# A change to a kernel

A Trainium2 kernel in Tile. Each change is traced through the code before it is run; then its result is given, and at the end why.

## The inputs

From the reference program:

~~~python
D_MODEL = 1024
BATCH = 1
SEQ = 512
DEPTH = 1
MEM_LEN = 256
HEAD_DIM = 64
N_MIXERS = 4
MIX_W = 256
Q_BLOCK = 128
NSA_HEADS = 4
NSA_KV_HEADS = 2
NSA_GROUP = NSA_HEADS // NSA_KV_HEADS
CMP_LEN = 32
CMP_STRIDE = 16
CMP_HID = 256
SEL_BLOCK = 64
SEL_TOPK = 8
WINDOW = 512
FORCE_SCORE = 1e4
SB_HEADS = 4
RNN_W = 256
RNN_BLOCKS = 4
RNN_BW = RNN_W // RNN_BLOCKS
CONV_W = 4
LRU_C = 8.0
MLA_HEADS = 4
MLA_Q_RANK = 192
MLA_KV_RANK = 128
MLA_NOPE = 64
MLA_ROPE = 32
MLA_V = 64
ROPE_THETA = 10000.0
X_HEADS = 4
X_HEAD_DIM = 128
N_GROUPS = 4
EXPERTS_PER_GROUP = 8
N_EXPERTS = N_GROUPS * EXPERTS_PER_GROUP
TOPK_IN_GROUP = 2
D_EXPERT = 512
EXPERT_CHUNK = 256
DN_ALPHA = (2.0 * DEPTH) ** 0.25
DN_BETA = (8.0 * DEPTH) ** -0.25
LN_EPS = 1e-5
RMS_EPS = 1e-6
IN_OFFSETS = tuple(int(o) for o in np.concatenate([[0], np.cumsum(IN_SPLITS)[:-1]]))
N_IN = sum(IN_SPLITS)
kernel_name = 'hybrid_nsa_sb_rglru_mla_hmoe_deepnorm'
~~~

The reference program's inputs, by name, type and shape:

~~~text
x: float32 [1, 512, 1024]
mem: float32 [1, 256, 1024]
w_in: float32 [1, 1024, 6764]
nsa_cmp_pos: float32 [1, 2, 32, 64]
nsa_cmp_w1: float32 [1, 2, 2048, 256]
nsa_cmp_w2: float32 [1, 2, 256, 64]
rnn_conv_w: float32 [1, 4, 256]
rnn_conv_b: float32 [1, 256]
rnn_ga_w: float32 [1, 4, 64, 64]
rnn_ga_b: float32 [1, 256]
rnn_gx_w: float32 [1, 4, 64, 64]
rnn_gx_b: float32 [1, 256]
rnn_lambda: float32 [1, 256]
mla_q_norm: float32 [1, 192]
mla_kv_norm: float32 [1, 128]
mla_w_uq: float32 [1, 192, 384]
mla_w_ukv: float32 [1, 128, 512]
w_branch: float32 [1, 4, 256, 1024]
w_out: float32 [1, 1024, 1024]
ln1_g: float32 [1, 1024]
ln1_b: float32 [1, 1024]
x_wq: float32 [1, 1024, 512]
x_wkv: float32 [1, 1024, 1024]
x_wo: float32 [1, 512, 1024]
ln2_g: float32 [1, 1024]
ln2_b: float32 [1, 1024]
moe_rg_w: float32 [1, 1024, 4]
moe_rg_b: float32 [1, 4]
moe_re_w: float32 [1, 1024, 32]
moe_re_b: float32 [1, 32]
moe_w_gu: float32 [1, 32, 1024, 1024]
moe_w_down: float32 [1, 32, 512, 1024]
ln3_g: float32 [1, 1024]
ln3_b: float32 [1, 1024]
~~~

## The kernel

This version passes the check below. Parts that the changes do not touch are left out, as marked.

~~~python
from contextlib import ExitStack
import numpy as np
import concourse.bass as bass
import concourse.bacc as bacc
import concourse.tile as tile
from concourse import mybir
from concourse.ap import dram_disjoint_views
from concourse.bass_utils import run_bass_kernel_spmd
F32 = mybir.dt.float32
F32R = mybir.dt.float32r
BF16 = mybir.dt.bfloat16
F16 = mybir.dt.float16
I32 = mybir.dt.int32
U32 = mybir.dt.uint32
AF = mybir.ActivationFunctionType
ALU = mybir.AluOpType
AX = mybir.AxisListType
PSUM = bass.MemoryType.PSUM
S = 512
D = 1024
NT = 4
NK = 8
E = 32
ALPHA = 2.0 ** 0.25
NEG = -1.0e30
SLOT = 64
SPAN = (0, 1), (0, 1, 2), (1, 2, 3), (2, 3)
RW = 40
IN_BUFS = 23
S_BUFS = 8
SW = 520
BR_BUFS = 4
_W = (256, 128, 128, 128, 128, 128, 128, 12, 256, 256, 256, 256, 256, 192, 128, 32, 4096)
_O = np.concatenate([[0], np.cumsum(_W)[:-1]]).astype(int)
(O_AQ, O_AKC, O_AVC, O_AKS, O_AVS, O_AKW, O_AVW, O_AG, O_BQ, O_BK, O_BV, O_CX, O_CG, O_DCQ, O_DCKV,
 O_DKR, O_MG) = [int(o) for o in _O]
N_IN = int(sum(_W))
T_KC, T_VC, T_Q0, T_Q1, T_KS, T_KW, T_MIX, T_BQ0, T_BQ1, T_BK0, T_BK1, T_CKV, T_CQ, T_X0, T_X1, T_G0, T_G1 = range(17)
def _r(a, n):
    return np.arange(a, a + n)
_TILES = [
    _r(O_AKC, 128), _r(O_AVC, 128), _r(O_AQ, 128), _r(O_AQ + 128, 128), _r(O_AKS, 128), _r(O_AKW, 128),
    np.concatenate([_r(O_DCQ + 128, 64), _r(O_DKR, 32), _r(O_AG, 12), np.full(20, N_IN)]),
    _r(O_BQ, 128), _r(O_BQ + 128, 128), _r(O_BK, 128), _r(O_BK + 128, 128),
    _r(O_DCKV, 128), _r(O_DCQ, 128),
    _r(O_CX, 128), _r(O_CX + 128, 128), _r(O_CG, 128), _r(O_CG + 128, 128),
]
_C_IDENT = 0
_C_ALIBI = 128
_C_CAUSAL = _C_ALIBI + 512
_C_SB1 = _C_CAUSAL + 512
_C_SB0 = _C_SB1 + 128
_C_END = _C_SB0 + 128
_C_CMP = _C_END
_C_ROPE = _C_CMP + 512
_C_PERM = _C_ROPE + 512
_C_ALL = _C_PERM + 128
_M_IOTA = 0
_M_IDX = 0
_M_GRP = 256
_M_SLOT = _M_GRP + 32
_M_LIM = _M_SLOT + 16
_M_END = _M_LIM + 8
_M_TRI = _M_END
_M_ALL = _M_TRI + 128
_P_CONVW = 0
_P_CONVB = 8
_P_GAB = 10
_P_GXB = 12
_P_LAM = 14
_P_QN = 16
_P_KVN = 18
_P_POS = 19
_P_W2 = 51
_P_END = _P_W2 + 256
def _constants():
    f = np.float32
    c = np.zeros((128, _C_ALL), f)
    p = np.arange(128)[:, None]
    j = np.arange(512)[None, :] - 384
    c[:, _C_IDENT:_C_IDENT + 128] = np.eye(128, dtype=f)
    c[:, _C_ALIBI:_C_ALIBI + 512] = np.where(j <= p, -0.25 * (p - j) * 8.0, NEG * 8.0)
    c[:, _C_CAUSAL:_C_CAUSAL + 512] = np.where(j <= p, 0.0, NEG * 8.0)
    k = np.arange(128)[None, :]
    c[:, _C_SB1:_C_SB1 + 128] = (k >= p)
    c[:, _C_SB0:_C_SB0 + 128] = (k < p)
    cb = np.full((128, 4, 4, 32), NEG * 8.0)
    blk = np.arange(31) * 16 + 31
    for q in range(4):
        for h in range(4):
            dist = (128 * q + p) - blk[None, :]
            cb[:, q, h, :31] = np.where(dist >= 0, -0.25 * dist * 8.0, NEG * 8.0)
    c[:, _C_CMP:_C_CMP + 512] = cb.reshape(128, 512)
    inv = np.power(f(10000.0), -np.arange(0, 32, 2, dtype=f) / f(32))
    ang = np.arange(512, dtype=f)[:, None] * inv[None, :]
    co, si = np.cos(ang).T, np.sin(ang).T
    c[64:80, _C_ROPE:_C_ROPE + 512] = co
    c[80:96, _C_ROPE:_C_ROPE + 512] = co
    c[96:112, _C_ROPE:_C_ROPE + 512] = -si
    c[112:128, _C_ROPE:_C_ROPE + 512] = si
    for i in range(32):
        c[64 + (i + 16) % 32, _C_PERM + 96 + i] = 1.0
    m = np.zeros((128, _M_ALL), f)
    m[:, _M_IOTA:_M_IOTA + 256] = np.arange(256)[None, :]
    m[:, _M_TRI:_M_TRI + 128] = (p < k)
    m[:, _M_GRP:_M_GRP + 32] = np.arange(32)[None, :] // 8
    m[:, _M_SLOT:_M_SLOT + 16] = p + 128 * np.arange(16)[None, :]
    m[:, _M_LIM:_M_LIM + 4] = (1.0, 1.0, -1.0, -1.0)
    m[:, _M_LIM + 4:_M_LIM + 8] = (-1.5, -2.5, 0.5, 1.5)
    return c, m
def _ktiles(w, n):
    k, c = w.shape
    return np.ascontiguousarray(w.reshape(k // 128, 128, c // n, n).transpose(2, 1, 0, 3))
def _prep(inp):
    g = {n: np.asarray(v) for n, v in inp.items()}
    f = np.float32
    a = {}
    a["cst"], a["mcst"] = _constants()
    x = g["x"][0]
    a["x"] = np.ascontiguousarray(x)
    a["xT"] = np.ascontiguousarray(x.T).reshape(8, 128, 512)
    w = np.concatenate([g["w_in"][0], np.zeros((D, 1), f)], 1)
    a["winf"] = np.stack([_ktiles(w[:, t], 128)[0].reshape(128, 1024) for t in _TILES])
    wv = w[:, np.concatenate([_r(O_AVS, 128), _r(O_AVW, 128), _r(O_BV, 256)])]
    a["wv"] = np.ascontiguousarray(wv.reshape(4, 2, 128, 512).transpose(0, 2, 1, 3)).reshape(4, 128, 1024)
    a["wing"] = _ktiles(g["w_in"][0][:, O_MG:], 128).reshape(32, 128, 1024)
    wb = g["w_branch"][0].reshape(4, 2, 128, 2, 4, 128)
    a["wbr"] = np.ascontiguousarray(wb.transpose(0, 3, 2, 4, 1, 5)).reshape(8, 128, 1024)
    wo = g["w_out"][0].reshape(4, 2, 128, 2, 512)
    a["wout"] = np.ascontiguousarray(wo.transpose(3, 0, 2, 1, 4)).reshape(8, 128, 1024)
    a["wq"] = _ktiles(g["x_wq"][0], 128).reshape(4, 128, 1024)
    a["wk"] = _ktiles(g["x_wkv"][0][:, :512], 128).reshape(4, 128, 1024)
    v = g["x_wkv"][0][:, 512:].reshape(4, 2, 128, 512)
    a["wxv"] = np.ascontiguousarray(v.transpose(0, 2, 1, 3)).reshape(4, 128, 1024)
    mt = g["mem"][0].T.reshape(2, 4, 128, 256)
    a["memT"] = np.ascontiguousarray(mt.transpose(0, 2, 1, 3)).reshape(2, 128, 1024)
    a["wxo"] = np.ascontiguousarray(g["x_wo"][0]).reshape(4, 128, 1024)
    for n in ("ln1", "ln2", "ln3"):
        a[n] = np.stack([g[n + "_g"][0], g[n + "_b"][0]])
    rw = np.concatenate([g["moe_rg_w"][0], np.zeros((D, 4), f), g["moe_re_w"][0]], 1)
    a["rw"] = np.ascontiguousarray(rw.reshape(8, 128, RW).transpose(1, 0, 2)).reshape(128, 8 * RW)
    a["gbt"] = np.concatenate([g[n][0].reshape(8, 128) for n in ("ln2_g", "ln2_b", "ln3_g", "ln3_b")]).T.copy()
    a["rb"] = np.concatenate([g["moe_rg_b"][0], np.full(4, -3.0e38, f), g["moe_re_b"][0]])[None, :]
    gu = g["moe_w_gu"][0].reshape(E, 4, 2, 128, 1024)
    a["gu"] = np.ascontiguousarray(gu.transpose(0, 1, 3, 2, 4)).reshape(E, 4, 128, 2048)
    dn = g["moe_w_down"][0].reshape(E, 4, 128, 2, 2, 256)
    a["dn"] = np.ascontiguousarray(dn.transpose(0, 3, 2, 4, 1, 5)).reshape(E, 2, 128, 2048)
    a["w1"] = np.ascontiguousarray(g["nsa_cmp_w1"][0].reshape(2, 4, 4, 128, 256).transpose(1, 0, 3, 2, 4)).reshape(8, 128, 1024)
    p = np.zeros((128, _P_END), f)
    p[:, _P_CONVW:_P_CONVW + 8] = g["rnn_conv_w"][0].reshape(4, 2, 128).transpose(2, 1, 0).reshape(128, 8)
    for o, n in ((_P_CONVB, "rnn_conv_b"), (_P_GAB, "rnn_ga_b"), (_P_GXB, "rnn_gx_b"), (_P_LAM, "rnn_lambda")):
        p[:, o:o + 2] = g[n][0].reshape(2, 128).T
    qn = g["mla_q_norm"][0]
    p[:, _P_QN] = qn[:128]
    p[:64, _P_QN + 1] = qn[128:]
    p[:, _P_KVN] = g["mla_kv_norm"][0]
    p[:, _P_POS:_P_POS + 32] = g["nsa_cmp_pos"][0].reshape(2, 16, 128).transpose(2, 0, 1).reshape(128, 32)
    w = np.zeros((128, 2, 2, 128), f)
    for o, n in enumerate(("rnn_ga_w", "rnn_gx_w")):
        for i in range(4):
            t, s = divmod(i, 2)
            w[64 * s:64 * s + 64, o, t, 64 * s:64 * s + 64] = g[n][0][i]
    w2 = np.zeros((128, 3, 512), f)
    uq = g["mla_w_uq"][0].reshape(192, 4, 96)
    uq = np.concatenate([uq, uq[:, :, 80:96], uq[:, :, 64:80]], 2).reshape(192, 512)
    w2[:, 0] = uq[:128]
    w2[:64, 1] = uq[128:]
    ukv = g["mla_w_ukv"][0].reshape(128, 4, 128)
    w2[:, 2, :256] = ukv[:, :, :64].reshape(128, 256)
    w2[:, 2, 256:] = ukv[:, :, 64:].reshape(128, 256)
    a["wsm"] = np.stack([w2[:, :2].reshape(128, 1024),
                         np.concatenate([w2[:, 2], w.reshape(128, 512)], 1)])
    p[:, _P_W2:_P_W2 + 256] = g["nsa_cmp_w2"][0].reshape(2, 2, 128, 64).transpose(2, 0, 1, 3).reshape(128, 256)
    a["prm"] = p
    return a
def f32(ap):
    return ap.bitcast(F32)
class K:
    def __init__(self, tc, a, dbg=None):
        self.tc, self.nc, self.a, self.dbg = tc, tc.nc, a, dbg or {}
        self.n = 0
    def t(self, pool, shape, dt=F32, tag=None, bufs=None):
        self.n += 1
        kw = {} if bufs is None else {"bufs": bufs}
        return pool.tile(shape, dt, tag=tag, name=f"{tag}_{self.n}", **kw)
    def pool(self, st, name, bufs=1, **kw):
        return st.enter_context(self.tc.tile_pool(name=name, bufs=bufs, **kw))
    def dump(self, name, ap):
        if name in self.dbg:
            self.nc.sync.dma_start(self.dbg[name], ap)
    def raw(self, src, wp=None):
        t = self.t(wp or self.wp, [128, 1024], F32, "raw", 3)
        self.nc.sync.dma_start(t, src)
        return t
    def split(self, h, l, src):
        self.nc.scalar.activation(h, src, AF.Copy)
        self.nc.vector.tensor_tensor(l, src, f32(h), op=ALU.subtract)
    def wsplit(self, src, pool=False, r=None, wp=None):
        r = self.raw(src, wp) if r is None else r
        h = self.t(wp or self.wp, [128, 1024], F32R, "wh", 2 if wp is None else 3)
        l = self.t(wp or self.wp, [128, 1024], F32R, "wl", 2 if wp is None else 3)
        self.nc.scalar.activation(h, r, AF.Copy)
        (self.nc.gpsimd if pool else self.nc.vector).tensor_tensor(l, r, f32(h), op=ALU.subtract)
        return h, l
    def recip(self, t):
        for i in range(0, t.shape[1], 128):
            self.nc.vector.reciprocal(t[:, i:i + 128], t[:, i:i + 128])
    def mm(self, out, lhsT, rhs, start, stop):
        self.nc.tensor.matmul(out, lhsT, rhs, start=start, stop=stop, skip_group_check=True)
    def mm3(self, out, pairs, start=True, stop=True):
        n = len(pairs)
        for s in range(3):
            for i, (lh, ll, rh, rl) in enumerate(pairs):
                self.mm(out, ll if s == 2 else lh, rl if s == 1 else rh, start and s == 0 and i == 0,
                        stop and s == 2 and i == n - 1)
    def build(self):
        with ExitStack() as st:
            self.base = self.pool(st, "base")
            self.ident = self.t(self.base, [128, 128], F32, "ident")
            self.wp = self.pool(st, "wp")
            self.front()
            self.right = self.pool(st, "right", side="right")
            self.engines = {e.engine for e in (self.nc.tensor, self.nc.vector, self.nc.scalar)}
            with ExitStack() as order:
                self.mid(st, order)
                self.moe(st, order)
    def front(self):
        nc, a = self.nc, self.a
        with ExitStack() as st:
            cp = self.pool(st, "fconst")
            ip = self.pool(st, "fin")
            fp = self.pool(st, "fwork")
            ps = self.pool(st, "fps", space=PSUM)
# ... lines 234 to 277 left out
    def cc(self, o, n):
        return self.cst[:, o - 128:o - 128 + n]
    def pp(self, o, n=1):
        return self.prm[:, o:o + n]
# ... lines 282 to 286 left out
        def weight(i, half):
            r, h, l = [z[:, 512 * half:512 * half + 512] for z in w[i]]
            nc.sync.dma_start(r, a["winf"][(T_KC, T_VC)[i]][:, 512 * half:512 * half + 512])
            nc.scalar.activation(h, r, AF.Copy)
            (nc.gpsimd if i else nc.vector).tensor_tensor(l, r, f32(h), op=ALU.subtract)
        def column(k):
            r = self.t(self.ip, [128, 512], F32, "in", IN_BUFS)
            nc.sync.dma_start(r, a["xT"][k])
            self.split(self.XH[:, k, :], self.XL[:, k, :], r)
# ... lines 296 to 306 left out
    def first_proj(self, w):
        ps = [self.t(self.ps, [128, 512], F32, "mm", 3) for _ in range(2)]
        for i in range(2):
            for k in range(NK):
                _, h, l = [z[:, 128 * k:128 * k + 128] for z in w[i]]
                for s, (x, y) in enumerate(((h, self.XH), (h, self.XL), (l, self.XH))):
                    self.mm(ps[i], x, y[:, k, :], k == 0 and s == 0, k == NK - 1 and s == 2)
        return ps
    def proj(self, t, r=None):
        h, l = self.wsplit(self.a["winf"][t], r=r)
        ps = self.t(self.ps, [128, 512], F32, "mm", 3)
        self.mm3(ps, [(h[:, 128 * k:128 * k + 128], l[:, 128 * k:128 * k + 128], self.XH[:, k, :], self.XL[:, k, :])
                      for k in range(NK)])
        return ps
    def copy_out(self, ps, tag=None, bufs=None):
        t = self.t(self.ip, [128, 512], F32, tag, bufs) if tag else self.t(self.fp, [128, SW], F32, "S", S_BUFS)[:, :512]
        self.nc.scalar.activation(t, ps, AF.Copy)
        return t
    def stack_q(self, ps, scales=(1.0, 1.0)):
        nc = self.nc
        out = []
        for i in range(2):
            own, oth = slice(64 * i, 64 * i + 64), slice(64 - 64 * i, 128 - 64 * i)
            s = self.t(self.ip, [128, 512], F32R, "in", IN_BUFS)
            nc.scalar.activation(s[own], ps[own], AF.Copy, scale=scales[i])
            nc.vector.scalar_tensor_tensor(s[oth], ps[own], scales[i], f32(s[own]), op0=ALU.mult, op1=ALU.subtract)
            out.append(s)
        return out
# ... lines 335 to 347 left out
    def nsa_gates(self):
        nc = self.nc
        p = self.t(self.ps, [128, 512], F32, "t", 2)
        for q in range(NT):
            nc.tensor.transpose(p[:, 128 * q:128 * q + 128], self.tmix[:, 128 * q:128 * q + 128], self.ident)
        g = self.t(self.cp, [128, 4, 12], F32, "g12")
        nc.scalar.activation(g, p.rearrange("p (q c) -> p q c", c=128)[:, :, 96:108], AF.Tanh, scale=0.5)
        nc.vector.tensor_scalar(g, g, 0.5, 0.5, op0=ALU.mult, op1=ALU.add)
        self.g12 = g
# ... lines 357 to 369 left out
    def gelu2(self, x, n):
        nc = self.nc
        s = self.stile()[:, :n]
        nc.scalar.activation(s, x, AF.Square)
        nc.vector.tensor_scalar(s, s, 0.044715, 1.0, op0=ALU.mult, op1=ALU.add)
        nc.vector.tensor_tensor(s, s, x, op=ALU.mult)
        nc.scalar.activation(s, s, AF.Tanh, scale=float(np.sqrt(2.0 / np.pi)))
        nc.vector.scalar_tensor_tensor(s, s, 1.0, x, op0=ALU.add, op1=ALU.mult)
        return s
    def stile(self):
        return self.t(self.fp, [128, SW], F32, "S", S_BUFS)
# ... lines 381 to 404 left out
    def compress_hidden(self, c):
        ph = self.chid
        r = [[], []]
        for j in range(2):
            for i in range(2):
                t = self.t(self.ip, [128, 512], F32, "in", IN_BUFS)
                self.nc.sync.dma_start(t, self.a["w1"][2 * c + i][:, 512 * j:512 * j + 512])
                r[i].append(t)
        for j in range(4):
            for i in range(2):
                self.mm(ph[64 * i:64 * i + 64, 0:256], self.cw[i][c // 2][:, 4 * (c % 2) + j].rearrange("p g c -> p (g c)"),
                        r[i][j // 2][:, 256 * (j % 2):256 * (j % 2) + 256], c == 0 and j == 0, c == 3 and j == 3)
    def compress(self):
        nc, fp = self.nc, self.fp
# ... lines 419 to 495 left out
        tiles = []
# ... lines 497 to 513 left out
    def score64(self, qs, kh, kl):
        def f(q):
            n = max(256, 128 * (q + 1))
            ps = self.t(self.ps, [128, 512], F32, "s", 2)
            for i, k in enumerate((kh, kl)):
                self.mm(ps[:, :n], qs[:, 128 * q:128 * q + 128], k[:, :n], i == 0, i == 1)
            return ps
        return f
    def pv_pair(self, o, pairs, value, start, stop):
        for n, kt in enumerate((2, 3, 1, 0)):
            for i in (1, 0):
                self.mm(o[64 * i:64 * i + 64, 128 * kt:512], value(i, kt), pairs[i][kt][1], start and n == 0, stop and n == NT - 1)
    def branch(self, o):
        h = self.t(self.fp, [128, 512], F32R, "brh", BR_BUFS)
        l = self.t(self.fp, [128, 512], F32R, "brl", BR_BUFS)
        self.split(h, l, o)
        return h, l
# ... lines 531 to 543 left out
    def sb_proj(self):
        qs = self.stack_q(self.proj(T_BQ0)) + self.stack_q(self.proj(T_BQ1))
        ks = self.stack_k(self.proj(T_BK0)) + self.stack_k(self.proj(T_BK1))
        return qs, ks
# ... lines 548 to 669 left out
                def score(q, qh=qh, ql=ql, kh=khs[h], kl=kls[h]):
                    n = max(256, 128 * (q + 1))
                    sp = self.t(ps, [128, 512], F32, "s", 2)
                    tk = slice(128 * q, 128 * q + 128)
                    self.mm3(sp[:, :n], [(qh[0:96, tk], ql[0:96, tk], kh[0:96, :n], kl[0:96, :n])])
                    return sp
# ... lines 676 to 785 left out
    def mixed(self, mix):
        nc = self.nc
        self.XH = self.t(self.base, [128, 8, 512], F32R, "XH")
        self.XL = self.t(self.base, [128, 8, 512], F32R, "XL")
        for d in range(8):
            nc.scalar.activation(self.XH[:, d, :], mix[d], AF.Copy, scale=0.5)
            nc.vector.scalar_tensor_tensor(self.XL[:, d, :], mix[d], 0.5, f32(self.XH[:, d, :]), op0=ALU.mult, op1=ALU.subtract)
    def load_ln(self, pool, name, tag=None, bufs=None, queue=None):
        src = self.a[name]
        out = []
        for i in range(2):
            t = self.t(pool, [128, 1024], F32, tag[i] if tag else f"ln{i}", bufs)
            (queue or self.nc.gpsimd).dma_start(t, bass.AP(tensor=src.tensor, offset=src.offset + 1024 * i, ap=[[0, 128], [1, 1024]]))
            out.append(t)
        return out
    def residual(self, stat, q, ch, p, scale):
        z = self.xt[q][:, 512 * ch:512 * ch + 512]
        self.nc.vector.scalar_tensor_tensor(z, z, scale, p, op0=ALU.mult, op1=ALU.add, accum_out=stat[:, ch:ch + 1])
    def norm_whole(self, z, stat, scr):
        nc = self.nc
        c = lambda i: stat[:, i:i + 1]
        nc.vector.tensor_scalar(c(2), c(0), c(1), -1.0 / D, op0=ALU.add, op1=ALU.mult)
        nc.scalar.activation(scr, z, AF.Square, bias=c(2), accum_out=c(3))
        nc.vector.tensor_scalar(c(4), c(3), 1.0 / D, 1e-5, op0=ALU.mult, op1=ALU.add)
        nc.gpsimd.tensor_tensor(c(5), c(4), self.mhalf, op=ALU.pow)
    def norm_square(self, stat, q, ch, scr):
        c = lambda i: stat[:, i:i + 1]
        if ch == 0:
            self.nc.vector.tensor_scalar(c(8), c(0), -2.0 / D ** 1.5, None, op0=ALU.mult)
        cs = slice(512 * ch, 512 * ch + 512)
        self.nc.scalar.activation(scr, self.xt[q][:, cs], AF.Square, scale=D ** -0.5, bias=c(8), accum_out=c(3 + ch))
    def norm_stats(self, stat):
        nc = self.nc
        c = lambda i: stat[:, i:i + 1]
        nc.vector.tensor_tensor(c(9), c(1), c(0), op=ALU.subtract)
        nc.vector.tensor_scalar(c(2), c(0), c(1), -1.0 / D, op0=ALU.add, op1=ALU.mult)
        nc.vector.tensor_scalar(c(7), c(9), -1.0 / D ** 2, None, op0=ALU.mult)
        nc.vector.tensor_scalar(c(7), c(9), c(7), 1e-5, op0=ALU.mult, op1=ALU.add)
    def norm_rstd(self, stat):
        nc = self.nc
        c = lambda i: stat[:, i:i + 1]
        nc.vector.scalar_tensor_tensor(c(3), c(3), c(7), c(4), op0=ALU.add, op1=ALU.add)
        nc.gpsimd.tensor_tensor(c(5), c(3), self.mhalf, op=ALU.pow)
        nc.gpsimd.tensor_tensor(c(6), c(2), c(5), op=ALU.mult)
    def norm_apply(self, z, stat, gb):
        nc = self.nc
        c = lambda i: stat[:, i:i + 1]
        for h in range(2):
            cs = slice(512 * h, 512 * h + 512)
            nc.vector.scalar_tensor_tensor(z[:, cs], z[:, cs], c(2), gb[0][:, cs], op0=ALU.add, op1=ALU.mult)
            nc.vector.scalar_tensor_tensor(z[:, cs], z[:, cs], c(5), gb[1][:, cs], op0=ALU.mult, op1=ALU.add)
    def gains(self, ps, ch, src=None):
        src = self.gba if src is None else src
        out = []
        for i in range(2):
            p = self.t(ps, [128, 512], F32, "s", 2)
            for k in range(4):
                r = NK * i + 4 * ch + k
                self.mm(p[:, 128 * k:128 * k + 128], src[:, r:r + 1].to_broadcast([128, 128]), self.ident, True, True)
            out.append(p)
        return out
    def rejoin(self, qs):
        for q in qs:
            self.xt[q] = self.t(self.right, [128, 1024], F32, f"xt{q}", 1)
            self.nc.gpsimd.indirect_dma_start(out=self.xt[q], out_offset=None, in_=self.zd[:, :],
                                              in_offset=bass.IndirectOffsetOnAxis(ap=self.idx[:, q:q + 1], axis=0))
    def respread(self, qs):
        if qs[0] == 0:
            self.XH, self.XL = [[self.t(self.wp, [128, 1024], F32R, tag, 2) for _ in range(2)] for tag in ("wh", "wl")]
        elif qs[0] == 2:
            base = self.t(self.base, [128, 4, 1024], F32R, "XH")
            self.XH += [base[:, 0, :], base[:, 2, :]]
            self.XL += [base[:, 1, :], base[:, 3, :]]
        for q in qs:
            self.nc.scalar.activation(self.XH[q], self.xt[q], AF.Copy)
            self.nc.vector.tensor_tensor(self.XL[q], self.xt[q], f32(self.XH[q]), op=ALU.subtract)
    def regain(self, ch, gb, qs):
        for q in qs:
            z = self.xt[q][:, 512 * ch:512 * ch + 512]
            self.nc.vector.tensor_tensor(z, z, gb[0], op=ALU.mult)
            self.nc.vector.tensor_tensor(z, z, gb[1], op=ALU.add)
    def mid(self, outer, order):
# ... lines 868 to 880 left out
        with ExitStack() as st:
# ... lines 882 to 891 left out
            XH, XL = self.XH, self.XL
            with ExitStack() as sw:
                pre = self.pool(sw, "pre", side="right")
                def product(acc, w, kk, q):
                    tk, (h, l) = slice(128 * q, 128 * q + 128), w
                    self.mm3(acc, [(XH[:, 2 * kk + i, tk], XL[:, 2 * kk + i, tk], h[:, 512 * i:512 * i + 512],
                                    l[:, 512 * i:512 * i + 512]) for i in range(2)], start=kk == 0, stop=kk == 3)
                def chunk(j):
                    return self.wsplit(a["wout"][j], wp=pre if 3 <= j < 7 else None)
# ... lines 901 to 940 left out
            TH = self.t(self.base, [128, 8, 512], F32R, "XH")
            TL = self.t(self.base, [128, 8, 512], F32R, "XL")
# ... lines 943 to 970 left out
            def run(g):
                for _ in g:
                    pass
            qs = []
            def project(f):
                h, l = ws[f]
                p = self.t(ps, [128, 512], F32, "acc", 4)
                for s in range(3):
                    for k in range(NK):
                        self.mm(p, (l if s == 2 else h)[:, 128 * k:128 * k + 128], (TL if s == 1 else TH)[:, k, :],
                                s == 0 and k == 0, s == 2 and k == NK - 1)
                        if s == 1 and k == 3:
                            yield
                qh, ql = [self.t(mp, [128, 512], F32R, t, 3) for t in ("qh", "ql")] if f else qhl
                self.split(qh, ql, p)
                qs.append((qh, ql))
            probs = {}
            raws = {}
            def score(f):
                products(f)
                soften(f)
# ... lines 992 to 1035 left out
            def attend(f):
                po = self.t(ps, [128, 512], F32, "acc", 4)
                for m in range(2):
                    self.mm(po, vm[:, m, 128 * f:128 * f + 128], probs[f][m], m == 0, m == 1)
                self.split(oh[:, f, :], ol[:, f, :], po[:, :384])
                self.split(oh3[:, f, :], ol3[:, f, :], po[:, 384:])
            acc, wide = {}, []
            def widen(k, pool):
                if k < 2:
                    h = self.t(self.wp, [128, 1024], F32R, "wh", 2)
                    l = self.t(self.wp, [128, 1024], F32R, "wl", 2)
                else:
                    h, l = base[:, 2 * k - 4, :], base[:, 2 * k - 3, :]
                nc.scalar.activation(h, raw[k], AF.Copy)
                (nc.gpsimd if pool else nc.vector).tensor_tensor(l, raw[k], f32(h), op=ALU.subtract)
                wide.append((h, l))
            def out(q, ch, ks, tag="acc"):
                cs = slice(512 * ch, 512 * ch + 512)
                tk, oq = (slice(0, 128), (oh3, ol3)) if q == 3 else (slice(128 * q, 128 * q + 128), (oh, ol))
                if (q, ch) not in acc:
                    acc[q, ch] = self.t(ps, [128, 512], F32, tag, 4 if tag == "acc" else 2)
                for k in ks:
                    h, l = wide[k]
                    for s in range(3):
                        self.mm(acc[q, ch], oq[s == 2][:, k, tk], (l if s == 1 else h)[:, cs],
                                k == 0 and s == 0, k == 3 and s == 2)
            run(project(0))
            ws.append(self.wsplit(a["wq"][2]))
# ... lines 1064 to 1103 left out
            def rest(q, ch):
                self.residual(stat[q], q, ch, acc[q, ch], ALPHA)
                square(q, ch)
            def square(q, ch):
                self.norm_square(stat[q], q, ch, self.t(mq, [128, 1024], BF16, "sq")[:, :512])
                if ch == 1:
                    self.norm_stats(stat[q])
            def turn_z(q, ch):
                if ch == 0:
                    zT[q] = self.t(mq, [128, 8, 128], F32, "zT", 2)
                p = self.t(ps, [128, 512], F32, "t", 2)
                for k in range(4):
                    kk = 4 * ch + k
                    nc.tensor.transpose(p[:, 128 * k:128 * k + 128], self.xt[q][:, 128 * kk:128 * kk + 128], self.ident)
                nc.scalar.activation(zT[q][:, 4 * ch:4 * ch + 4, :], p.rearrange("p (k c) -> p k c", c=128), AF.Copy)
            def logits(q, ks=range(NK)):
                if q not in pls:
                    pls[q] = pls[q - 1][:, 256:512] if q % 2 else self.t(ps, [128, 512], F32, "s", 2)
                for k in ks:
                    self.mm(pls[q][:, :RW], zT[q][:, k, :], rw[:, k, :], k == 0, k == NK - 1)
            def spread(q):
                z = self.xt[q]
                nc.scalar.activation(z, z, AF.Identity, scale=stat[q][:, 5:6], bias=stat[q][:, 6:7])
                nc.scalar.dma_start(self.zd[128 * q:128 * q + 128, :], z)
                nc.scalar.activation(self.XH[q], z, AF.Copy)
            def lower(q):
                nc.vector.tensor_tensor(self.XL[q], self.xt[q], f32(self.XH[q]), op=ALU.subtract)
            def pick(q):
                return self.route(mq, q, pls[q][:, :RW], rb, stat[q])
            def choose(*g, n=99):
                while g and n:
                    g = [r for r in g if next(r, self) is None]
                    n -= 1
            hot = {}
            def mark(q):
                yield from self.place(mq, q, pls[q][:, 128:128 + E])
                hot[q] = yield from self.onehot_steps(q, self.sid[q], 256)
# ... lines 1141 to 1145 left out
            def layer(k):
                for t in late:
                    out(*t, [k])
# ... lines 1149 to 1228 left out
    def records(self, pool, tag):
        self.rec = self.t(pool, [128, NT, 8], F32, tag)
        self.eidx = [self.rec[:, q, 0:2] for q in range(NT)]
        self.rk = [self.rec[:, q, 2:4] for q in range(NT)]
        self.w = self.rec[:, :, 4:6]
# ... lines 1234 to 1254 left out
    def parts(self, src, t, r):
        nc = self.nc
        nc.vector.tensor_copy(t[:, 0], src)
        for i in (1, 2):
            nc.vector.tensor_tensor(r, r if i == 2 else src, t[:, i - 1], op=ALU.subtract)
            nc.vector.tensor_copy(t[:, i], r)
        return t
# ... lines 1262 to 1278 left out
    def sort_records(self, ps):
        p = self.t(ps, [128, 512], F32, "s", 2)
        for t in range(NT):
            for q in range(NT):
                self.mm(p[:, 24 * t:24 * t + 24].rearrange("p (i c) -> p i c", c=8), self.perm[q][:, 128 * t:128 * t + 128],
                        self.rec3[:, :, q], q == 0, q == NT - 1)
        return p
# ... lines 1286 to 1383 left out
    def count(self, mp, ps):
        nc = self.nc
        p = self.t(ps, [128, 512], F32, "s", 2)
        self.mm(p[:, 0:NT], self.tri[:, 128:129].to_broadcast([128, 128]), self.bad, True, True)
        more = self.t(mp, [128, 2], F32, "more")
        nc.vector.tensor_reduce(more[:, 0:1], p[:, 0:NT], axis=AX.X, op=ALU.max)
        nc.vector.tensor_scalar(more[:, 1:2], more[:, 0:1], 0.0, float(S), op0=ALU.is_gt, op1=ALU.mult)
        nc.vector.tensor_tensor(more[:, 0:1], self.most, more[:, 1:2], op=ALU.add)
        nc.vector.tensor_copy(self.cnt, more[:, 0:1])
# ... lines 1393 to 1409 left out
    def slot_rows(self, mp, p):
        nc = self.nc
        span = SPAN[p // 4]
        cs = slice(128 * span[0], 128 * span[-1] + 128)
        c = self.mc[:, _M_SLOT + p:_M_SLOT + p + 1]
        ohT = self.t(mp, [128, 512], F32R, "ohT", 2)
        ws = self.t(mp, [128, 3], F32, "ws", 3)
        nc.vector.tensor_scalar(ohT[:, cs], self.rows[0][:, cs], c, None, op0=ALU.is_equal)
        nc.vector.scalar_tensor_tensor(ohT[:, cs], self.rows[1][:, cs], c, f32(ohT[:, cs]), op0=ALU.is_equal, op1=ALU.add)
        for j in range(2):
            e = self.t(self.m0, [128, 512], F32, "wt", 2)
            nc.vector.scalar_tensor_tensor(e[:, cs], self.rows[j][:, cs], c, self.rows[2 + j][:, cs], op0=ALU.is_equal, op1=ALU.mult, accum_out=ws[:, j:j + 1])
        nc.vector.tensor_tensor(ws[:, 2:3], ws[:, 0:1], ws[:, 1:2], op=ALU.add)
        return ohT, ws[:, 2:3]
    def onehot_steps(self, q, rel, n):
        nc = self.nc
        oh = self.t(self.m0, [128, 256], F32R, f"oh{q}", 1)[:, :n]
        io = self.mc[:, _M_IOTA:_M_IOTA + n]
        t = self.t(self.m0, [128, 512], F32, "wt", 2)[:, :256][:, :n]
        nc.vector.tensor_scalar(t, io, rel[:, 0:1], None, op0=ALU.is_equal)
        yield
        nc.vector.scalar_tensor_tensor(oh, io, rel[:, 1:2], t, op0=ALU.is_equal, op1=ALU.add)
        return oh
    def onehots(self, rel, n, tiles=range(NT)):
        steps = [self.onehot_steps(q, rel[q], n) for q in tiles]
        out = []
        for i in range(0, len(steps), 2):
            for g in steps[i:i + 2]:
                next(g)
            out += [self.last(g) for g in steps[i:i + 2]]
        return dict(zip(tiles, out))
    def last(self, g):
        try:
            while True:
                next(g)
        except StopIteration as e:
            return e.value
    def weigh(self, rel, n):
        nc = self.nc
        io = self.mc[:, _M_IOTA:_M_IOTA + n]
        wo = [self.t(self.m0, [128, 256], F32, f"oh{q}", 1)[:, :n] for q in range(NT)]
        for q in range(NT):
            t = [self.t(self.m0, [128, 512], F32, "wt", 2)[:, :256][:, :n] for _ in range(2)]
            for j in range(2):
                nc.vector.tensor_scalar(t[j], io, rel[q][:, j:j + 1], self.w[:, q, j:j + 1], op0=ALU.is_equal, op1=ALU.mult)
            nc.vector.tensor_tensor(wo[q], t[0], t[1], op=ALU.add)
        return wo
    def collect(self, oh, q, bs, blocks=None, first=0, final=NT - 1, parts=(0, 1)):
        for b in bs:
            p = (blocks or self.blocks)[b]
            for i in range(2):
                d = 2 * b + i
                for j in parts:
                    xs = (self.XH, self.XL)[j]
                    self.mm(p[:, i, :oh.shape[1]], xs[q][:, 128 * d:128 * d + 128], oh, q == first and i == 0 and j == 0, q == final and j == 1)
    def deliver(self, p, b, dst):
        for k, t in enumerate(dst):
            w = t.shape[2]
            for d in (2 * b, 2 * b + 1):
                self.nc.scalar.activation(t[:, d, :], p[:, d - 2 * b, w * k:w * k + w], AF.Identity,
                                          scale=self.gbt[:, d:d + 1], bias=self.gbt[:, NK + d:NK + d + 1])
    def gather(self, ps, oh, dst, work=iter(())):
        for b in range(4):
            p = self.t(ps, [128, 2, 256], F32, "acc", 4)
            for q in oh:
                self.collect(oh[q], q, [b], {b: p}, min(oh), max(oh))
            self.deliver(p, b, dst)
            next(work, None)
            next(work, None)
    def slots(self, mp, ps, wo, cols):
        nc = self.nc
        n = cols.stop - cols.start
        pt = self.t(ps, [128, 512], F32, "s", 2)
        for q in range(NT):
            nc.tensor.transpose(pt[:n, 128 * q:128 * q + 128], wo[q][:, cols], self.ident)
        ohT = self.t(mp, [128, 512], F32R, "ohT", 2)
        ws = self.t(mp, [128, 1], F32, "ws", 3)
        nc.scalar.activation(ohT[:n], pt[:n], AF.Copy, accum_out=ws[:n])
        nc.vector.tensor_scalar(ohT[:n], pt[:n], 0.0, None, op0=ALU.not_equal)
        return ohT, ws
    def combine(self, ps, rows, ohT, yh, yl, tiles=range(NT), wide=False, sums={}):
        for i in range(2 * len(tiles)):
            ch, q = i // len(tiles), tiles[i % len(tiles)]
            cs = slice(512 * ch, 512 * ch + 512)
            p = self.t(ps, [128, 512], F32, "acc", 4) if wide == 2 or wide and i % 4 > 1 else self.t(ps, [128, 512], F32, "s", 2)
            self.mm(p, ohT[:rows, 128 * q:128 * q + 128], yh[:rows, cs], True, False)
            self.mm(p, ohT[:rows, 128 * q:128 * q + 128], yl[:rows, cs], False, True)
            z = self.xt[q][:, cs]
            kw = {"accum_out": sums[q][:, ch:ch + 1]} if q in sums else {}
            self.nc.vector.scalar_tensor_tensor(z, z, 1.0, p, op0=ALU.mult, op1=ALU.add, **kw)
            yield
    def halves(self, mp):
        t = self.t(mp, [128, 1024], F32, "hh", 1)
        return t[:, :512], t[:, 512:]
    def load(self, u, slot):
        src, (lo, hi, whole) = self.src[u], slot
        self.got[u], self.slot[u] = (lo, hi), slot
        if whole is not None and u not in self.apart:
            self.nc.sync.dma_start(whole, src)
        else:
# ... lines 1510 to 1517 left out
    def pair(self, t):
        return t[:, 0:1024], t[:, 1024:2048], t
    def load_first(self):
# ... lines 1521 to 1525 left out
        self.got, self.slot, self.eaten, self.later = {}, {}, set(), []
        n = len(self.src)
        self.apart = {n - 2, n - 1}
        self.in_ring = [j for j in range(n) if j not in self.once and j not in self.again.values()]
        for j in self.in_ring[:len(self.homes)]:
            self.load(j, self.homes[self.ci]())
# ... lines 1532 to 1534 left out
    def eat(self, *us):
        self.eaten.update(us)
        size = len(self.homes)
        while self.ci < len(self.in_ring) and self.in_ring[self.ci - size] in self.eaten:
            self.load(self.in_ring[self.ci], self.homes[self.ci % size]())
            self.ci += 1
        for u in us:
            if u in self.again:
                self.load(self.again[u], self.slot[u])
    def hidden(self, pg, xg, p, k):
        us = [12 * p + 2 * (k // 2) + i for i in range(2)]
        for ch in range(2):
            for i in (1, 0):
                self.mm(pg[ch][64 * i:64 * i + 64], xg[:, k, 64 * i:64 * i + 64],
                        self.got[us[i]][k % 2][:, 512 * ch:512 * ch + 512], k == 0, k == NK - 1)
        if k % 2:
            self.eat(*us)
    def activate(self, mp, pg):
        h, hT = self.halves(mp)
        with self.tc.high_priority():
            self.nc.scalar.activation(h, pg[0], AF.Silu)
            self.nc.vector.tensor_tensor(h, h, pg[1], op=ALU.mult)
        return h, hT
    def turn(self, ps, h, hT):
        pt = self.t(ps, [128, 512], F32, "t", 2)
        with self.tc.high_priority():
            for k in range(4):
                self.nc.tensor.transpose(pt[:, 128 * k:128 * k + 128], h[:, 128 * k:128 * k + 128], self.ident)
            self.nc.scalar.activation(hT, pt, AF.Copy)
    def down(self, ps, hT, p):
        py = [self.t(ps, [128, 512], F32, "t", 2) for _ in range(2)]
        quarters = [y[:, 256 * i:256 * i + 256] for y in py for i in range(2)]
        for c in range(4):
            self.down_quarter(quarters, hT, p, c, (1, 0))
        return py
    def down_quarter(self, py, hT, p, c, experts):
        us = [12 * p + 8 + 2 * (c // 2) + i for i in range(2)]
        for k in range(4):
            for i in experts:
                self.mm(py[c][64 * i:64 * i + 64], hT[:, 128 * k + 64 * i:128 * k + 64 * i + 64],
                        self.got[us[i]][c % 2][:, 256 * k:256 * k + 256], k == 0, k == 3)
        if c % 2:
            self.eat(*[us[i] for i in experts])
    def scaled(self, py, ws):
        nc = self.nc
        yh = self.t(self.m2, [128, 1024], F32R, "yh", 1)
        yl = self.t(self.m2, [128, 1024], F32R, "yl", 1)
        for ch in range(2):
            cs = slice(512 * ch, 512 * ch + 512)
            nc.scalar.activation(yh[:, cs], py[ch], AF.Copy, scale=ws)
            nc.vector.scalar_tensor_tensor(yl[:, cs], py[ch], ws, f32(yh[:, cs]), op0=ALU.mult, op1=ALU.subtract)
        return yh, yl
    def ship(self, q):
        o, ix, z = self.views.pop(), self.idx[:, q:q + 1], self.xt[q]
        self.nc.gpsimd.indirect_dma_start(out=o, out_offset=bass.IndirectOffsetOnAxis(ap=ix, axis=0), in_=z, in_offset=None)
    def settle(self, q, stat):
        for ch in range(2):
            self.norm_square(stat, q, ch, self.t(self.m0, [128, 512], F32, "wt", 2))
        self.norm_stats(stat)
        self.norm_rstd(stat)
        self.norm_apply(self.xt[q], stat, self.gb3)
        self.ship(q)
    def finish(self, mp, ps, hT, p, ohT, ws):
        nc = self.nc
        y = [self.t(self.m2, [128, 2, 2, 256], F32R, tag, 1) for tag in ("yh", "yl")]
        stat = self.t(mp, [128, 16, 2], F32, "stat")
        span = SPAN[-1]
        v = lambda i: stat[:, i]
        c = lambda i, q: stat[:, i, q - span[0]:q - span[0] + 1]
        py, acc = {}, {}
        def down(b):
            py[b] = self.t(ps, [128, 512], F32, "ts"[b % 2], 2)[:, :256]
            self.down_quarter(py, hT, p, b, (1, 0))
        def scale(b):
            o = y[b % 2][:, b // 2]
            nc.scalar.activation(o[:, 0], py[b], AF.Copy, scale=ws)
            nc.vector.scalar_tensor_tensor(o[:, 1], py[b], ws, f32(o[:, 0]), op0=ALU.mult, op1=ALU.subtract)
        def spill(b):
            t = self.t(ps, [128, 512], F32, "acc", 4)
            acc[b] = [t[:, 256 * n:256 * n + 256] for n in range(2)]
            for i in range(2):
                for n, q in enumerate(span):
                    self.mm(acc[b][n], ohT[:, 128 * q:128 * q + 128], y[b % 2][:, b // 2, i], i == 0 and n == 0, i == 1)
        def add(b):
            for n, q in enumerate(span):
                z = self.xt[q][:, 256 * b:256 * b + 256]
                nc.vector.scalar_tensor_tensor(z, z, 1.0, acc[b][n], op0=ALU.mult, op1=ALU.add, accum_out=c(b, q))
        def square(b):
            for q in span:
                nc.scalar.activation(self.t(self.m0, [128, 512], F32, "wt", 2)[:, :256], self.xt[q][:, 256 * b:256 * b + 256], AF.Square,
                                     scale=D ** -0.5, bias=c(4, q), accum_out=c(5 + b, q))
        def tt(o, x, y, op):
            nc.vector.tensor_tensor(v(o), v(x), v(y), op=op)
        def stt(o, x, s, y, op0, op1):
            nc.vector.scalar_tensor_tensor(v(o), v(x), s, v(y), op0=op0, op1=op1)
        down(0)
        scale(0)
        down(1)
        scale(1)
        spill(0)
        add(0)
        nc.vector.tensor_scalar(v(4), v(0), -4.0 / D ** 1.5, None, op0=ALU.mult)
        square(0)
        down(2)
        spill(1)
        scale(2)
        add(1)
        square(1)
        tt(9, 0, 1, ALU.add)
        spill(2)
        down(3)
        add(2)
        scale(3)
        square(2)
        tt(9, 9, 2, ALU.add)
        nc.vector.tensor_scalar(v(9), v(9), -1.0 / D, None, op0=ALU.mult)
        stt(10, 4, -D ** 0.5, 9, ALU.mult, ALU.add)
        stt(5, 5, 1e-5, 6, ALU.add, ALU.add)
        spill(3)
        add(3)
        square(3)
        stt(9, 3, -1.0 / D, 9, ALU.mult, ALU.add)
        stt(10, 3, -1.0 / D, 10, ALU.mult, ALU.add)
        tt(5, 5, 7, ALU.add)
        stt(10, 10, -1.0, 10, ALU.mult, ALU.mult)
        gb = self.gb3
        def part(q, h):
            cs = slice(512 * h, 512 * h + 512)
            return self.xt[q][:, cs], gb[0][:, cs], gb[1][:, cs]
        def centre(q, h):
            z, g, _ = part(q, h)
            nc.vector.scalar_tensor_tensor(z, z, c(9, q), g, op0=ALU.add, op1=ALU.mult)
        def apply(q, h):
            z, _, b = part(q, h)
            nc.vector.scalar_tensor_tensor(z, z, c(11, q), b, op0=ALU.mult, op1=ALU.add)
        tt(5, 5, 10, ALU.add)
        centre(span[0], 0)
        tt(5, 5, 8, ALU.add)
        nc.gpsimd.tensor_tensor(v(11), v(5), self.mhalf.to_broadcast([128, 2]), op=ALU.pow)
        centre(span[0], 1)
        centre(span[1], 0)
        for h in range(2):
            apply(span[0], h)
        self.ship(span[0])
        centre(span[1], 1)
        for h in range(2):
            apply(span[1], h)
        self.ship(span[1])
    def overflow(self, m1, mp, ps):
        nc, tc, a = self.nc, self.tc, self.a
        most = nc.values_load(self.cnt[0:1, 0:1], min_val=0, max_val=2 * S)
        with tc.If(most > SLOT):
            off = self.t(mp, [128, 1], F32, "off")
            eid = self.t(mp, [128, 1], F32, "eid")
            nc.vector.memset(off, 0.0)
            with tc.For_i(SLOT, most, SLOT):
                nc.vector.tensor_scalar(off, off, float(SLOT), None, op0=ALU.add)
                nc.vector.memset(eid, 0.0)
                with tc.For_i(0, E, 1) as e:
                    self.overflow_expert(m1, mp, ps, off, eid, a["gu"][bass.ds(e, 1)], a["dn"][bass.ds(e, 1)])
                    nc.vector.tensor_scalar(eid, eid, 1.0, None, op0=ALU.add)
    def overflow_expert(self, m1, mp, ps, off, eid, gu, dn):
        nc = self.nc
        rel = [self.t(mp, [128, 2], F32, f"rel{q}", 2) for q in range(NT)]
        for q in range(NT):
            nc.vector.tensor_scalar(rel[q], self.eidx[q], eid, -1.0e6, op0=ALU.is_equal, op1=ALU.mult)
            nc.vector.scalar_tensor_tensor(rel[q], self.rk[q], off, rel[q], op0=ALU.subtract, op1=ALU.add)
            nc.vector.tensor_scalar(rel[q], rel[q], 1.0e6, None, op0=ALU.add)
        oh = self.onehots(rel, SLOT)
        xg = self.t(mp, [128, 8, 128], F32, "xg", 2)[:, :, :SLOT]
        self.gather(ps, oh, [xg])
        wo = self.weigh(rel, SLOT)
        ohT, ws = self.slots(m1, ps, wo, slice(0, SLOT))
        def stream(src, n, width, parts):
            for c in range(n):
                w = self.t(self.m2, [128, 1024], F32, ("yh", "yl")[c % 2], 1)
                nc.gpsimd.dma_start(w, src[0, c // 2, :, 1024 * (c % 2):1024 * (c % 2) + 1024])
                for i in range(1024 // width):
                    out, lhs, start, stop = parts(c, i)
                    self.mm(out[:SLOT], lhs, w[:, width * i:width * i + width], start, stop)
        pg = [self.t(ps, [128, 512], F32, "acc", 4) for _ in range(2)]
        stream(gu, NK, 512, lambda c, i: (pg[i], xg[:, c, :], c == 0, c == NK - 1))
        h, hT = self.halves(mp)
        nc.scalar.activation(h[:SLOT], pg[0][:SLOT], AF.Silu)
        nc.vector.tensor_tensor(h[:SLOT], h[:SLOT], pg[1][:SLOT], op=ALU.mult)
        pt = self.t(ps, [128, 512], F32, "s", 2)
        for k in range(4):
            nc.tensor.transpose(pt[:, SLOT * k:SLOT * k + SLOT], h[:SLOT, 128 * k:128 * k + 128], self.ident[:SLOT, :SLOT])
        nc.scalar.activation(hT[:, :4 * SLOT], pt[:, :4 * SLOT], AF.Copy)
        py = [self.t(ps, [128, 512], F32, "t", 2) for _ in range(2)]
        stream(dn, 4, 256, lambda c, k: (py[c // 2][:, 256 * (c % 2):256 * (c % 2) + 256], hT[:, SLOT * k:SLOT * k + SLOT], k == 0, k == 3))
        yh = self.t(self.m2, [128, 1024], F32R, "yh", 1)
        yl = self.t(self.m2, [128, 1024], F32R, "yl", 1)
        for ch in range(2):
            cs = slice(512 * ch, 512 * ch + 512)
            nc.scalar.activation(yh[:SLOT, cs], py[ch][:SLOT], AF.Copy, scale=ws[:SLOT])
            nc.vector.scalar_tensor_tensor(yl[:SLOT, cs], py[ch][:SLOT], ws[:SLOT], f32(yh[:SLOT, cs]), op0=ALU.mult, op1=ALU.subtract)
        for _ in self.combine(ps, SLOT, ohT, yh, yl):
            pass
    def moe(self, st, order):
        nc, ps = self.nc, self.ops
        self.ci = 0
        self.views = dram_disjoint_views(self.a["out"], 4)
        pool = lambda name: self.pool(st, name, reuse_waits="tile")
        rings = [pool("ringC"), pool("ringD")]
        self.m2 = pool("moe2")
        mp = m1 = pool("moe1")
        whole = [self.t(self.ringA, [128, 2048], F32, f"ring{i}") for i in range(4)]
        self.lone.append(self.t(self.ringA, [128, 1024], F32, "ring4"))
        whole += [*[self.t(self.ringB, [128, 2048], F32, f"ring{i}") for i in range(3)], self.left[:, 0, :], self.left[:, 1, :]]
        tail = [self.t(r, [128, 2048], F32, f"ring{i}") for r, n in zip(rings, (4, 1)) for i in range(n)]
        split = [(self.lone[i], self.lone[j], None) for i, j in ((4, 0), (1, 2))]
        ring = [self.pair(t) for t in whole[:7]] + split[:1] + [self.pair(t) for t in whole[7:]] + split[1:] + [self.pair(t) for t in tail]
        self.homes = [lambda s=s: s for s in ring]
        one = lambda pool, tag, bufs=1: self.t(pool, [128, 1024], F32, tag, bufs)
        held = []
        def part(i):
            if not held:
                held.append(self.t(self.base, [128, 4, 1024], F32, "XH").rearrange("p (a b) c -> p a (b c)", b=2))
            return self.pair(held[0][:, i, :])
        self.once = {7: lambda: (self.lone[3], one(mp, "hh"), None), 8: lambda: (one(self.m2, "yh"), one(self.m2, "yl"), None),
                     9: lambda: (one(self.right, "xt0"), one(self.right, "xt1"), None),
                     10: lambda: (one(self.wp, "wh", 2), one(self.wp, "wl", 2), None),
                     11: lambda: (one(self.wp, "wh", 2), one(self.wp, "wl", 2), None),
                     21: lambda: part(0), 22: lambda: part(1), 23: lambda: (one(self.right, "xt2"), one(self.right, "xt3"), None)}
        self.again = {21: 36, 22: 37, 23: 38}
        n = E // 2
        def prep(qd):
            if qd:
                nc.vector.tensor_scalar(self.sids, self.sids, -256.0, None, op0=ALU.add)
            return self.onehots(self.sid, 256, SPAN[qd // 2])
        def fetch(oh, work):
            xg = [self.t(mp, [128, 8, 128], F32, "xg", 2) for _ in range(2)]
            self.gather(ps, oh, xg, work)
            return xg
        self.load_first()
        xgs = [self.t(mp, [128, 8, 128], F32, "xg", 2) for _ in range(2)]
        for b in range(4):
            self.deliver(self.blocks[b], b, xgs)
        self.route_weights(m1, self.sp_counts)
        self.permutation(m1)
        done = None
        stats = self.t(m1, [128, 2, 10], F32, "st")
        stats = [stats[:, q] for q in (0, 1)]
        sums = {7: {0: stats[0]}, 11: {1: stats[1]}}
        for p in range(n):
            span = SPAN[(p - 1) // 4] if p else ()
            work = iter(()) if done is None else self.combine(ps, 128, *done, tiles=span, wide=1 + (p == 1), sums=sums.get(p - 1, {}))
            if p == n // 2 - 1:
                ohT, ws = self.slot_rows(m1, p)
                for _ in work:
                    pass
                self.overflow(m1, mp, ps)
            pg = [self.t(ps, [128, 512], F32, "acc" if p else "t", 4 if p else 2) for _ in range(2)]
            for k in range(NK):
                self.hidden(pg, xgs[p % 2], p, k)
                if p and k == 0 and p != n // 2 - 1:
                    ohT, ws = self.slot_rows(m1, p)
                if p % 2 and p + 1 < n and k == 3:
                    oh = prep((p + 1) // 2)
                if p == 3 and k == 3:
                    self.rejoin((2, 3))
                if p == n - 1 and k in (3, 5):
                    next(work)
                    next(work)
            if p == 1:
                self.respread((0, 1))
            h, hT = self.activate(mp, pg)
            if p == 0:
                rec = self.sort_records(ps)
            elif p == 1:
                gb = self.gains(ps, 0)
            else:
                for _ in range(4):
                    next(work, None)
            self.turn(ps, h, hT)
            if p == n - 1:
                self.finish(mp, ps, hT, p, ohT, ws)
                break
            if p == 0:
                self.use_records(m1, rec, ps)
            elif p == 1:
                self.regain(0, gb, (0, 1))
            else:
                for _ in work:
                    pass
            if p == 1:
                py = self.down(ps, hT, p)
            if p in (3, 4):
                self.respread((p - 1,))
            if p == 3:
                py = self.down(ps, hT, p)
            if p % 2 and p + 1 < n:
                xgs = fetch(oh, iter(()))
            if p == 1:
                gb = self.gains(ps, 1)
                self.regain(1, gb, (0, 1))
                for _ in work:
                    pass
            if p not in (1, 3):
                py = self.down(ps, hT, p)
            if p == 0:
                self.token_rows(m1, ps)
                ohT, ws = self.slot_rows(m1, p)
                self.rejoin((0, 1))
            done = (ohT, *self.scaled(py, ws))
            if p == 4:
                for ch in range(2):
                    self.regain(ch, self.gains(ps, ch), (2, 3))
            if p == 8:
                self.gb3 = [self.t(self.wp, [128, 1024], F32, tag, 2) for tag in ("wh", "wl")]
                for ch in range(2):
                    for t, g in zip(self.gb3, self.gains(ps, ch, self.gbt[:, 2 * NK:])):
                        nc.scalar.activation(t[:, 512 * ch:512 * ch + 512], g, AF.Copy)
            if p in (9, 13):
                self.settle(p // 12, stats[p // 12])
        order.close()
_IN = ("cst", "mcst", "x", "xT", "winf", "wv", "wing", "wbr", "wout", "wq", "wk", "wxv", "memT", "wxo", "ln1", "ln2", "ln3",
       "rw", "rb", "gbt", "gu", "dn", "w1", "prm", "wsm")
def kernel(**inputs):
    arrays = _prep(inputs)
    nc = bacc.Bacc("TRN2", target_bir_lowering=False, num_devices=1, dynamic_dma_scratch_size=1024)
    a = {n: nc.dram_tensor(n, arrays[n].shape, F32, kind="ExternalInput").ap() for n in _IN}
    a["out"] = nc.dram_tensor("out", (S, D), F32, kind="ExternalOutput").ap()
    with tile.TileContext(nc, schedule_with_timeline_sim=True) as tc:
        K(tc, a).build()
    r = run_bass_kernel_spmd(nc, [arrays], core_ids=[0])
    return r.results[0]["out"].reshape(1, S, D)
~~~

## The check

Each version is built for the chip and then run in the instruction-level simulator with its race detector on. The run must end, and the outputs must be finite and agree with the reference within bounds. A version can fail by a data race, a semaphore race, a deadlock, NaN or inf, wrong values, a read of memory that it has not written, or a refusal by the build. The simulator fills memory that was never written with NaN and refuses most reads of bytes that still belong to an earlier tile. Tile gives a tile its slot at its first write; tiles of one tag take their slots in the order in which the code first writes them, while other ready work may be reordered; a deadlock over slots is found when the kernel is built. The race detector takes semaphore waits and drains, with what follows from them, as order. Queue order serves between TensorE's matmuls and transposes, except in the row-tile case below; on another engine it does not order a compute instruction's write after an earlier compute instruction's read, whatever the distance. It also counts as data races, when nothing orders them, two engines on one PSUM bank and 32-partition quadrant, reads included; two matmuls from different row tiles of one tiling mode into one bank and quadrant; and two Pool instructions in which different Q7 cores both read or both write the same 16 partitions, the cores being counted from each operand's start partition. A wait on an engine's compute instruction covers its earlier compute instructions. Most reads of SBUF or PSUM bytes last written under another tensor's name are refused, padding included.

## Change 1, to the kernel above

~~~diff
--- before.py
+++ after.py
@@ -30,6 +30,7 @@
 S_BUFS = 8
 SW = 520
 BR_BUFS = 4
+OVER = 5
 _W = (256, 128, 128, 128, 128, 128, 128, 12, 256, 256, 256, 256, 256, 192, 128, 32, 4096)
 _O = np.concatenate([[0], np.cumsum(_W)[:-1]]).astype(int)
 (O_AQ, O_AKC, O_AVC, O_AKS, O_AVS, O_AKW, O_AVW, O_AG, O_BQ, O_BK, O_BV, O_CX, O_CG, O_DCQ, O_DCKV,
@@ -1780,7 +1781,7 @@
         for p in range(n):
             span = SPAN[(p - 1) // 4] if p else ()
             work = iter(()) if done is None else self.combine(ps, 128, *done, tiles=span, wide=1 + (p == 1), sums=sums.get(p - 1, {}))
-            if p == n // 2 - 1:
+            if p == OVER:
                 ohT, ws = self.slot_rows(m1, p)
                 for _ in work:
                     pass
@@ -1788,7 +1789,7 @@
             pg = [self.t(ps, [128, 512], F32, "acc" if p else "t", 4 if p else 2) for _ in range(2)]
             for k in range(NK):
                 self.hidden(pg, xgs[p % 2], p, k)
-                if p and k == 0 and p != n // 2 - 1:
+                if p and k == 0 and p != OVER:
                     ohT, ws = self.slot_rows(m1, p)
                 if p % 2 and p + 1 < n and k == 3:
                     oh = prep((p + 1) // 2)
~~~

### Trace

1. Hunk 1 adds the Python constant `OVER = 5`. Hunk 2 changes the guard of early `slot_rows`, drained `work` and `overflow` from `p == n // 2 - 1` (n = 16, so 7) to `p == OVER`. Hunk 3 changes the guard on the `k == 0` call of `slot_rows` to match. No tile, tag or shape is new; the tags whose order moves are xg, oh0..3, ohT, ws, wt, hh, yh, yl, and PSUM acc, s, t.

2. Is `slot_rows` called exactly once per pair? At p=0 it follows `token_rows`. At p=5 it comes before overflow and the `k == 0` call is skipped. At p=7 the `k == 0` call now runs, and the early one does not. p=15 takes the `k == 0` call as before. One call each, so `done` always has its `ohT, ws`.

3. Do all four token tiles exist at p=5? Overflow's `gather` reads `self.XH[q]`, `self.XL[q]` for q = 0..3. `respread((0, 1))` runs at p=1. `if p in (3, 4): self.respread((p - 1,))` fills q=2 at p=3, and that call appends base slices for 2 and 3; q=3 is written at p=4. Every operand is written one pair earlier at least.

4. Is `xt` in its final scale when overflow adds to it? Tiles 0,1 get `regain` in p=1. Tiles 2,3 are rejoined at p=3, k=3 and get `self.regain(ch, ..., (2, 3))` at the end of p=4. Overflow's `combine` over `range(NT)` comes after, so the added terms are not multiplied by the gain. At p=4 this would have failed; at 5 it does not.

5. Do the LayerNorm sums still include overflow? `sums` has keys 7 and 11, used at p=8 and p=12. The accumulation at p=8 reads the whole of xt[0] after its last update, and overflow at p=5 precedes it. Tile 3's sums come in `finish`. Only the fp32 addition order changes.

6. Does `prep` disturb the routing input? It subtracts 256 from `self.sids`, while `overflow_expert` forms `rel` from `eidx`, `rk`, `off` and `eid`, with `self.w` for weights. These are records set by `use_records` at p=0 (partly left out), before p=3 already uses sorted tiles. `self.cnt` comes from `count`, whose call is not printed; no printed line rewrites it between p=5 and 7.

7. xg, two slots: at p=5 the live pair was fetched at p=3 for p=4,5. xgs[0] was last read in `hidden` of p=4, xgs[1] is still needed. The loop body is traced once and takes one xg, the slot of xgs[0]. The fetch later in p=5 takes two more: the overflow tile is dead and xgs[1] has been read. An even OVER would need both live; 5 is odd.

8. ohT, two slots: p=4's is last read by the drained `work`; `slot_rows(5)` holds one and overflow's `slots` takes the other. At p=6 the overflow one is free. yh/yl, one slot: p=4's pair is consumed by drained `work`, then `stream` and the scaled result use it, then `scaled` of p=5. No wait returns on itself.

9. oh0..3, one slot each: `prep` at p=3 feeds the fetch in p=3 with oh0..2, and no fetch so far reads oh3, so they are dead. Overflow's `onehots`, then `weigh`, use them, and the next `prep` is at p=5, k=3, after. For p=5 that is `prep(3)`, SPAN[1] = (0,1,2), independent of overflow. hh: p=4's halves are read by its `down`, finished in code order.

10. Could borrowed buffers still hold weights? Units 36..38 reuse the slots of 21..23 and belong to p=3; they are eaten by k=3. Base "XH" and xt2/xt3 are therefore back before p=5. `gb3` at p=8 takes one wh and wl slot, those of XH[0], XL[0]: their last reader becomes the fetch in p=5 (SPAN[1]) instead of overflow at 7. XH[1] keeps the other slot for fetches at p=7, 9.

11. PSUM: at p=5 entry, py (t) is evacuated by `scaled`, the `gains` tiles (s) are read by `regain`, and pg (acc) is requested only after overflow. Overflow asks for two pg, one s, two t as before, in separate banks. The 64-row outputs start at partition 0, and `p[:, i, :64]` has one start flag per bank (`q == first and i == 0 and j == 0`), with disjoint columns for i=1, matching the bit clearing the Trainium skill's PSUM page gives.

12. Ring loads at the boundary: `eat` is keyed by unit number only. Units from 60 on are already in homes or waiting on eaten ones, none consumed inside overflow, whose weights come through yh/yl on the Pool queue. Part of `load` is left out, though its printed condition is by unit, not by p.

13. Weighing: no fault was found. The riskiest access is overflow's read and add on tiles 2 and 3, closed by `respread((3,))` and `regain(..., (2, 3))` at p=4. The residual doubt is scheduling across the If. The forecast is a pass.

Verdict before the run: it passes the check (chance of passing: 91 in 100).

### Result

The version passed the check. It also gave the right result on a Trainium2 chip.

## Why change 1 passed

A near version deadlocked:

~~~text
DeadlockException: Deadlock detected!
Tile xg_1275_6657 (needed by I-6595, BassTileConditionalBlock from kernel.py::1687) is waiting for a slot of tag 'xg' of pool 'moe1' (bufs=2); all of that tag's slots are held by xg_1241_6433, xg_1242_6434.
If the tiles on a line above must be live at the same time, raise bufs= for their tag or give some of them another tag.
  line 1860, in kernel: with tile.TileContext(nc, schedule_with_timeline_sim=True) as tc:
~~~

From that version to this one:

~~~diff
--- before.py
+++ after.py
@@ -31,5 +31,5 @@
 SW = 520
 BR_BUFS = 4
-OVER = 6
+OVER = 5
 _W = (256, 128, 128, 128, 128, 128, 128, 12, 256, 256, 256, 256, 256, 192, 128, 32, 4096)
 _O = np.concatenate([[0], np.cumsum(_W)[:-1]]).astype(int)
~~~

The narrowest point is the tag `xg`, which has two slots in pool `moe1`. An odd pair runs `xgs = fetch(oh, iter(()))`, which fills both slots for the next two pairs. `overflow_expert` also asks for one tile, `self.t(mp, [128, 8, 128], F32, "xg", 2)`.

At `p == 5` the tiles are those fetched at p=3. `xgs[0]` had its last read in `hidden` of p=4, and only `xgs[1]` is still needed by `self.hidden(pg, xgs[p % 2], p, k)`. One slot is therefore free for the conditional block. The next `fetch` comes after both uses.

With `OVER = 6` the block comes right after the fetch of p=5. Both tiles are unread: `xgs[0]` is needed at p=6 and `xgs[1]` at p=7, each after the block. The message says this: `xg_1275_6657`, needed by a `BassTileConditionalBlock`, waits while `xg_1241_6433` and `xg_1242_6434` hold all slots. That these are the p=5 pair is read from the code.

The value 5 also comes after `self.respread((p - 1,))` at p=4 and after the `regain` of tiles 2 and 3 in that pair. The gather thus has all four XH/XL tiles, and the overflow terms are not scaled by the gain. The deciding rule is slot lifetime, taken from the code and the message.

The trace in hindsight. The forecast was right. Step 7 decided it: one xg tile is dead at p=5, and "An even OVER would need both live" is what the near run shows for 6. Step 4's remark on p=4 is not run; by step 7's rule an even value would first meet the slot deadlock.

Step 11 is false in "Overflow asks for two pg, one s, two t". The printed code requests six acc tiles (four in `gather`, two pg), ten s tiles (one in `slots`, one for the transposes, eight in `combine`) and two t.

Step 13 ranks the xt tiles riskiest, though the near version broke at xg. Steps 6 and 12 rested partly on left-out lines. The pass settles the doubt about scheduling across the If for this build.

To carry over. When a conditional block is moved to another trip of a loop that prefetches in pairs, count which tiles of each shared tag are still unread at the new trip, and whether the block's own request has a free slot. Check too that all operands it reads or adds to have had by then every rescaling that must not multiply the added terms.
